# A change to a kernel

A Trainium2 kernel in Tile. Each change is traced through the code before it is run; then its result is given, and at the end why.

## The inputs

From the reference program:

~~~python
D_MODEL = 1024
BATCH = 1
SEQ = 2048
DEPTH = 1
CHUNK = 64
EXPAND = 2
E_A = EXPAND * D_MODEL // 2
E_B = EXPAND * D_MODEL // 2
A_GROUPS = 8
A_BLOCK = 128
B_GROUPS = 8
CONV_WIDTH = 31
PLE_DIM = 256
NORM_EPS = 1e-6
LN_EPS = 1e-5
N_IN = 3 * E_A + 3 * E_B + 2 * D_MODEL
SPLIT_IDX = [E_A, 2 * E_A, 3 * E_A, 3 * E_A + E_B, 3 * E_A + 2 * E_B,
             3 * E_A + 3 * E_B, 3 * E_A + 3 * E_B + D_MODEL]
kernel_name = "hybrid_gmlp_conformer_gated_trunk"
_drawn_inputs = setup_inputs
def setup_inputs(seed: int = 0) -> dict:
    key = jax.random.key(seed)
    ks = jax.random.split(key, 20)
    f32 = jnp.float32
    nrm = lambda k, shape, scale: jax.random.normal(k, shape, f32) * scale
    return {
        "x": nrm(ks[0], (BATCH, SEQ, D_MODEL), 1.0),
        "p": nrm(ks[1], (DEPTH, BATCH, SEQ, PLE_DIM), 1.0),
        "norm_g": 1.0 + nrm(ks[2], (DEPTH, D_MODEL), 0.05),
        "w_in": nrm(ks[3], (DEPTH, D_MODEL, N_IN), D_MODEL ** -0.5),
        "b_in": nrm(ks[4], (DEPTH, N_IN), 0.02),
        "a_ln_g": 1.0 + nrm(ks[5], (DEPTH, E_A), 0.05),
        "a_ln_b": nrm(ks[6], (DEPTH, E_A), 0.02),
        "a_ws": nrm(ks[7], (DEPTH, A_GROUPS, A_BLOCK, A_BLOCK), A_BLOCK ** -0.5),
        "a_bs": 1.0 + nrm(ks[8], (DEPTH, A_GROUPS, A_BLOCK), 0.1),
        "b_conv_w": nrm(ks[9], (DEPTH, CONV_WIDTH, E_B), CONV_WIDTH ** -0.5),
        "b_conv_b": nrm(ks[10], (DEPTH, E_B), 0.02),
        "b_gn_g": 1.0 + nrm(ks[11], (DEPTH, E_B), 0.05),
        "b_gn_b": nrm(ks[12], (DEPTH, E_B), 0.02),
        "w_pa": nrm(ks[13], (DEPTH, E_A, D_MODEL), E_A ** -0.5),
        "w_pb": nrm(ks[14], (DEPTH, E_B, D_MODEL), E_B ** -0.5),
        "w_out": nrm(ks[15], (DEPTH, D_MODEL, D_MODEL), D_MODEL ** -0.5),
        "ple_norm_g": 1.0 + nrm(ks[16], (DEPTH, D_MODEL), 0.05),
        "w_ple_gate": nrm(ks[17], (DEPTH, D_MODEL, D_MODEL), D_MODEL ** -0.5),
        "w_ple": nrm(ks[18], (DEPTH, PLE_DIM, D_MODEL), PLE_DIM ** -0.5),
        "final_g": 1.0 + nrm(ks[19], (D_MODEL,), 0.05),
    }
def setup_inputs(seed=0):
    import zlib
    import numpy as np
    out = dict(_drawn_inputs(seed))
    spreads = {}
    factors = {'b_in': 5.833,
     'a_ln_g': 6.916,
     'a_ln_b': 31.952,
     'a_bs': 3.316,
     'b_conv_b': 8.0,
     'b_gn_g': 5.645,
     'b_gn_b': 26.707,
     'ple_norm_g': 25.757}
    for name, (base, spread) in spreads.items():
        noise = np.random.default_rng([zlib.crc32(name.encode()), seed]).standard_normal(out[name].shape)
        drawn = base * np.exp(spread * noise) if base else spread * noise
        out[name] = __import__('jax').numpy.asarray(drawn.astype(out[name].dtype))
    for name, factor in factors.items():
        out[name] = (out[name] * factor).astype(out[name].dtype)
    return out
~~~

## The kernel

This version passes the check below.

~~~python
from contextlib import ExitStack
import concourse.bass as bass
import concourse.tile as tile
from concourse import mybir
from concourse._compat import with_exitstack
F32 = mybir.dt.float32
F32R = mybir.dt.float32r
AF = mybir.ActivationFunctionType
ALU = mybir.AluOpType
PSUM = bass.MemoryType.PSUM
P = 128
S = 2048
D = 1024
KT = D // P
TAPS = 31
HALO = TAPS - 1
PLE_K = 2
T = 512
NB = S // T
NT = T // P
RMS_EPS = 1e-6
LN_EPS = 1e-5
LATENCY, SAME = 130.0, {"dve": 60.0, "act": 60.0}
TABLE, DMA_NS, DMA_RATE = 1283.0, 2000.0, 360.0
WINDOW, GRACE, SWITCH = 1500, 50.0, 100
W = 2 * T
NS = S // W
WARM = 12
AHEAD, PACE = 12.0, (0.35, 0.35, 0.2, 0.65, 0.5)
LAG = (600, 600, 600, 600, 1000)
EARLY = 24
BUFS = {"B": 28, "c": 2, "d": 4, "w": 7, "r": 4, "s": 4, "a": 7, "n": 4}
ORDER = "G0 A0 z0 A1 G1 a0 b0 A2 z1 G2 a1 b1 A3 z2 G3 a2 b2 z3 a3 b3".split()
ORDER = [(o[0], int(o[1])) for o in ORDER]
PARTS = ("T1", "B11", "B22", "B21", "T2", "T3", "T4")
ALL = slice(0, T)
class Plan:
    def __init__(self, tc):
        self.tc = tc
        self.ops = []
        self.seen = {}
        self.rings = {}
        self.far = set()
        self.lag = 0
        self.rank = []
    def add(self, engine, ns, ins, out, *ins_, also=(), table=None):
        me, wait, tiles = len(self.ops), set(), set()
        aps = [(a, False) for a in ins_ if hasattr(a, "offset")] + [(a, True) for a in (out, *also)]
        for a, writes in aps:
            if a.space not in (bass.MemoryType.SB, PSUM) and a.name not in self.far:
                continue
            row = a.ap[0][0]
            first = a.offset % row
            last = first + sum(step * (n - 1) for step, n in a.ap[1:])
            past = self.seen.get(a.name)
            if past is None:
                past = self.seen[a.name] = []
                t = a.tensor
                self.rings.setdefault(t.tag, (t.tag_meta.bufs, []))[1].append(a.name)
            tiles.add(a.name)
            whole = a.space == PSUM
            over = [op for f, l, op, w in past if (w or writes) and (whole or (f <= last and first <= l))]
            wait.update(over)
            if writes:
                past[:] = [p for p in past if not (first <= p[0] and p[1] <= last)]
            past.append((first, last, me, writes))
        wait.discard(me)
        self.ops.append((engine, ns, ins, wait, tiles, table))
        self.rank.append(me + self.lag)
    def fix_order(self):
        ops, seq = self.ops, self.schedule()
        last = {}
        for i in seq:
            engine, many = ops[i][0], ops[i][2]
            for ins in many if isinstance(many, list) else [many]:
                if engine in last:
                    info = mybir.DependencyInfo(mybir.DependencyClass.NoSync, mybir.DependencyReason.DATA)
                    self.tc.add_manual_dep(ins.ins, last[engine], info, reason="plan")
                last[engine] = ins.ins.name
    def schedule(self):
        ops, rank = self.ops, self.rank
        n = len(ops)
        by_rank = sorted(range(n), key=lambda i: rank[i])
        users = [[] for _ in range(n)]
        left = [len(op[3]) for op in ops]
        for i, op in enumerate(ops):
            for p in op[3]:
                users[p].append(i)
        ring_of = {t: tag for tag, (_, ts) in self.rings.items() for t in ts}
        place = {t: k for _, ts in self.rings.values() for k, t in enumerate(ts)}
        uses = {}
        for op in ops:
            for t in op[4]:
                uses[t] = uses.get(t, 0) + 1
        opened = {tag: 0 for tag in self.rings}
        freed = {tag: [] for tag in self.rings}
        begun, last_use = set(), {}
        done = [0.0] * n
        cand = {e: set() for e in ("pe", "dve", "act", "dma")}
        ready = [0.0] * n
        for i in range(n):
            if not left[i]:
                cand[ops[i][0]].add(i)
        free = dict.fromkeys(cand, 0.0)
        table, order, oldest, gone = None, [], 0, [False] * n
        def slot(i):
            at = 0.0
            for t in ops[i][4]:
                if t in begun:
                    continue
                tag = ring_of[t]
                bufs = self.rings[tag][0]
                k = place[t]
                if opened[tag] != k:
                    return None
                if k >= bufs:
                    if len(freed[tag]) <= k - bufs:
                        return None
                    at = max(at, sorted(freed[tag])[k - bufs])
            return at
        while len(order) < n:
            while gone[by_rank[oldest]]:
                oldest += 1
            best = None
            for e, c in cand.items():
                picks = []
                for i in c:
                    if rank[i] > rank[by_rank[oldest]] + WINDOW:
                        continue
                    at = slot(i)
                    if at is not None:
                        picks.append((max(free[e], ready[i], at), i))
                if not picks:
                    continue
                t0 = min(picks)[0]
                near = [(t, i) for t, i in picks if t <= t0 + GRACE]
                start, i = min(near, key=lambda p: rank[p[1]] + (0 if ops[p[1]][5] in (None, table) else SWITCH))
                if best is None or start < best[0]:
                    best = (start, e, i)
            start, e, i = best
            ns = ops[i][1]
            if ops[i][5] not in (None, table) or isinstance(ops[i][2], list) and len(ops[i][2]) > 1:
                table = ops[i][5]
                ns += TABLE
            free[e] = start + ns
            done[i] = start + ns + (DMA_NS if e == "dma" else 0.0)
            cand[e].remove(i)
            gone[i] = True
            order.append(i)
            for t in ops[i][4]:
                if t not in begun:
                    begun.add(t)
                    opened[ring_of[t]] += 1
                uses[t] -= 1
                last_use[t] = max(last_use.get(t, 0.0), done[i] + LATENCY)
                if not uses[t]:
                    freed[ring_of[t]].append(last_use[t])
            for u in users[i]:
                same = ops[u][0] == e
                ready[u] = max(ready[u], done[i] + (SAME.get(e, 0.0) if same else LATENCY))
                left[u] -= 1
                if not left[u]:
                    cand[ops[u][0]].add(u)
        return order
class Sup:
    def __init__(self, s):
        self.s = s
        self.tok = slice(s * W, (s + 1) * W)
        self.at, self.raw, self.bv = {}, None, {}
        self.gu, self.sz, self.sg, self.hc = {}, {}, {}, {}
class Block:
    def __init__(self, i):
        self.i, self.s, self.h = i, i // 2, slice(i % 2 * T, i % 2 * T + T)
        self.tok = slice(i * T, (i + 1) * T)
        self.r = None
@with_exitstack
def hybrid_trunk_kernel(
    ctx, tc, x, xT, pT, w_s, w_v, w_pa, w_pa2, w_pb, w_pb2, w_out, w_pg, w_ple, wsT, bs, vecs, b_in, b_v, conv_w, consts, outT
):
    nc = tc.nc
    pe = nc.tensor
    cst = ctx.enter_context(tc.tile_pool(name="cst", bufs=1))
    sb = ctx.enter_context(tc.tile_pool(name="sb", bufs=1))
    psp = ctx.enter_context(tc.tile_pool(name="psp", bufs=1, space=PSUM))
    far = ctx.enter_context(tc.tile_pool(name="far", bufs=1, space=bass.MemoryType.DRAM))
    plan = Plan(tc)
    def tt(out, a, b, op):
        plan.add("dve", out.free_size() / 0.96 + 152, nc.vector.tensor_tensor(out, a, b, op), out, a, b)
    def stt(out, a, s, b, op0, op1):
        ins = nc.vector.scalar_tensor_tensor(out, a, s, b, op0, op1)
        plan.add("dve", out.free_size() / 0.96 + (152 if isinstance(s, float) else 211), ins, out, a, s, b)
    def ts(out, a, s0, s1, op0, op1=ALU.bypass):
        ins = nc.vector.tensor_scalar(out, a, s0, s1, op0, op1)
        plan.add("dve", out.free_size() / (0.96 if a.space == PSUM or out.free_size() < 256 else 1.92) + 170, ins, out, a, s0, s1)
    def ac(out, a, func, **kw):
        both = func == AF.Ln
        load = [nc.scalar.preload_act_table_set("natural_log_exp_and_others")] if both else []
        ins = nc.scalar.copy(out, a) if func == AF.Copy and not kw else nc.scalar.activation(out, a, func, **kw)
        table = None if func in (AF.Copy, AF.Identity, AF.Square) else AF.Ln if func == AF.Exp else func
        ns = out.free_size() / 1.2 + (163 if a.space == PSUM else 195) + 97 * sum(not isinstance(v, float) for v in kw.values())
        extra = [kw["accum_out"]] if "accum_out" in kw else []
        plan.add("act", ns, load + [ins], out, a, kw.get("bias"), kw.get("scale"), also=extra, table=table)
    def mm(out, lhsT, rhs, start, stop, **kw):
        n = rhs.free_size() / 2.4
        ns = 4 * n + 9 if rhs.dtype == F32 else n + 13.5
        plan.add("pe", ns, pe.matmul(out, lhsT=lhsT, rhs=rhs, start=start, stop=stop, **kw), out, lhsT, rhs)
    def words(a):
        return a.bitcast(F32) if a.dtype == F32R else a
    def dma(out, a):
        ns = 4 * P * out.free_size() / DMA_RATE
        plan.add("dma", ns, nc.sync.dma_start(words(out), words(a)), out, a)
    def memset(out, value):
        plan.add("dve", out.free_size() / 1.92 + 129, nc.vector.memset(out, value), out)
    def ring(tag, shape, dt=F32):
        return sb.tile([P, *shape], dt, name=tag, tag=tag, bufs=BUFS[tag])
    def work(dt=F32):
        return ring("a", [T], dt)
    class Tiles(list):
        pass
    def slots(n, dt=F32R):
        four = [[ring("B", [2, T], dt) for _ in range(n)] for _ in range(KT // 2)]
        out = []
        for i in range(n):
            out.append(Tiles(four[k // 2][i][:, k % 2, :] for k in range(KT)))
            out[i].tiles = [f[i] for f in four]
        return out
    def psum(tag="ps", bufs=6):
        return psp.tile([P, T], F32, name=tag, tag=tag, bufs=bufs)
    def dram(name, shape):
        t = far.tile([P, *shape], F32, name=name, tag=name)
        plan.far.add(t.name if hasattr(t, "name") else t[:].name)
        return t
    zero = work(F32R)
    memset(words(zero), 0.0)
    for _ in range(WARM):
        ps = psum()
        mm(ps, zero[:, :P], zero, True, True)
    eps = cst.tile([P, 2], F32, name="eps")
    memset(eps[:, 0:1], RMS_EPS)
    memset(eps[:, 1:2], LN_EPS)
    vec = cst.tile([P, 8, KT], F32, name="vec")
    g_x, g_aln, b_aln, b_cv, g_gn, b_gn, g_pl, g_fi = (vec[:, i, :] for i in range(8))
    half = cst.tile([P, 3, KT], F32, name="half")
    con = cst.tile([P, 2, P], F32, name="con")
    ident, o1024 = con[:, 0, :], con[:, 1, :]
    conr = cst.tile([P, 2, P], F32R, name="conr")
    centre, o128 = conr[:, 0, :], conr[:, 1, :]
    bi = cst.tile([P, 64], F32, name="bi")
    ws = cst.tile([P, KT, P], F32, name="ws")
    bt = cst.tile([P, KT, P], F32, name="bt")
    cw = cst.tile([P, KT, TAPS], F32, name="cw")
    shapes = {"xs": [3, 2 * NT], "bst": [2 * NT, 2, 6], "mv": [2 * NT, 2], "vs": [3, 2 * NT]}
    small = {k: cst.tile([P, *v], F32, name=k) for k, v in shapes.items()}
    def load_vectors():
        dma(vec, vecs)
    def load_constants():
        for i, g in enumerate((g_pl, g_fi)):
            ts(half[:, i, :], g, -0.5, None, ALU.mult)
        ts(half[:, 2, :], b_aln, float(D), None, ALU.mult)
        dma(con, consts[:, 0:2, :])
    def load_more_constants():
        con2 = work()[:, : 2 * P].rearrange("p (c i) -> p c i", i=P)
        dma(con2, consts[:, 2:4, :])
        ac(conr, con2, AF.Copy)
        dma(bi, b_in)
        dma(cw, conv_w)
        none = work()[:, : KT * HALO].rearrange("p (g i) -> p g i", i=HALO)
        memset(none, 0.0)
        dma(glu[:, :, :HALO], none)
    def setup_mixer():
        dma(ws, wsT)
        dma(bt, bs.partition_broadcast(P))
        memset(ws[64:128, :, 0:64], 0.0)
        for c in range(2):
            ps = psum()
            mm(ps, o1024, ws[:, 4 * c : 4 * c + 4, :], True, True)
            pv = ps.rearrange("p (g i) -> p g i", i=P)
            for j in range(4):
                g = 4 * c + j
                stt(bt[:, g, :], pv[:, j, :], half[:, 2, g : g + 1], bt[:, g, :], ALU.mult, ALU.add)
    kept_w = {}
    ple = dram("ple", [KT, S])
    part_a = dram("part_a", [KT, S])
    glu = dram("glu", [KT, HALO + S])
    far_of = [{k: dram(f"{k}{s}", [KT, W]) for k in ("V", "ya", "yb", "ga", "gb", "zb")} for s in range(NS)]
    for k in ("ya", "yb"):
        far_of[1][k + "sum"] = dram(k + "sum", [KT // 2, 4, T])
    far_of[1]["m"] = dram("m", [KT, W])
    def split(hi, lo, src):
        ac(hi, src, AF.Copy)
        tt(lo, src, words(hi), ALU.subtract)
    def load_w(w, n, keep=False, stay=False, use=True):
        shape = list(w.shape[1:])[1:]
        if stay:
            hi, lo = (ring("B", [2, T], F32R).rearrange("p c (k i) -> p (c k) i", i=P) for _ in range(2))
        else:
            hi, lo = ring("w", shape, F32R), ring("w", shape, F32R)
        kept = kept_w.get((w.name, n))
        if kept and use:
            for t, d in zip((hi, lo), kept):
                dma(t, d)
            return hi, lo
        raw = ring("r", shape)
        dma(raw, w[n])
        split(hi, lo, raw)
        if keep:
            kept = kept_w[w.name, n] = [dram(f"{w.name}_{n}{p}", shape) for p in "hl"]
            for t, d in zip((hi, lo), kept):
                dma(d, t)
        return hi, lo
    def load_units(s, w, pairs, keep=True):
        got = [[] for _ in pairs]
        if (w.name, pairs[0], 0) in kept_w:
            for i in range(7):
                for n, g in zip(pairs, got):
                    g.append(ring("w", [2, KT // 2, P], F32R))
                    dma(g[i], kept_w[w.name, n, i])
            return got
        src = []
        for n in pairs:
            raw = [ring("r", [2, T]) for _ in range(2)]
            for i in range(2):
                dma(raw[i], w[n, i].rearrange("p (c i) -> p c i", i=T))
            a21, a11, a22, a12 = raw[0][:, 0, :], raw[0][:, 1, :], raw[1][:, 0, :], raw[1][:, 1, :]
            src.append({"a21": a21, "a11": a11, "a22": a22, "a12": a12})
        def total(out, a, b):
            for q in src:
                q[out] = ring("s", [T])
                tt(q[out], q[a], q[b], ALU.add)
        total("s1", "a21", "a22")
        total("s2", "a11", "s1")
        for i, name in enumerate(("s1", "a11", "s4", "a12", "s2", "s3", "a22")):
            if name == "s4":
                total("s4", "a12", "s2")
            if name == "s3":
                total("s3", "a11", "a21")
            for n, q, g in zip(pairs, src, got):
                t = ring("w", [2, KT // 2, P], F32R)
                flat = t.rearrange("p c k i -> p c (k i)")
                split(flat[:, 0, :], flat[:, 1, :], q[name])
                g.append(t)
                if keep:
                    d = kept_w[w.name, n, i] = dram(f"{w.name}{n}_{i}", [2, KT // 2, P])
                    dma(d, t)
        return got
    def product(w, xh, xl, h=ALL):
        hi, lo = w
        ps = psum()[:, h]
        most = list(range(KT - 2))
        order = [(a, k) for k in most for a in "hm"] + [("l", k) for k in most] + [(a, k) for k in (KT - 2, KT - 1) for a in "hml"]
        for j, (a, k) in enumerate(order):
            mm(ps, (lo if a == "l" else hi)[:, k, :], (xl if a == "m" else xh)[k][:, h], j == 0, j == 3 * KT - 1)
        return ps
    def part(ps, w, x, start):
        n = KT // 2
        order = [(a, k) for k in range(n) for a in "hm"] + [("l", k) for k in range(n)]
        for j, (a, k) in enumerate(order):
            wk, xk = w[:, int(a == "l"), k, :], x[int(a == "m")][k]
            mm(ps, wk, xk, start and j == 0, j == 3 * n - 1, skip_group_check=True)
    def parts_of_unit(w, X):
        s1, a11, s4, a12, s2, s3, a22 = w
        e = psum()
        part(e, s1, X["T1"], True)
        p5 = work()
        ac(p5, e, AF.Copy, scale=-1.0)
        yield
        a = psum()
        part(a, a11, X["B11"], True)
        b = psum()
        ac(b, a, AF.Copy, scale=-1.0)
        yield
        part(e, s4, X["B22"], False)
        yield
        part(a, a12, X["B21"], False)
        yield
        part(b, s2, X["T2"], False)
        u2 = work()
        ac(u2, b, AF.Copy)
        tt(u2, e, u2, ALU.subtract)
        yield
        part(b, s3, X["T3"], False)
        tt(p5, b, p5, ALU.add)
        yield
        part(b, a22, X["T4"], False)
        return {(0, 0): a, (0, 1): u2, (1, 0): b, (1, 1): p5}
    def units(ws, X):
        todo, out = [parts_of_unit(w, X) for w in ws], {}
        while len(out) < len(ws):
            for i, u in enumerate(todo):
                try:
                    next(u)
                except StopIteration as end:
                    out[i] = end.value
        return [out[i] for i in range(len(ws))]
    def unit(w, X):
        return units([w], X)[0]
    def activated(got, func, n0):
        out = {}
        for (q, h), src in got.items():
            dst = src if src.space != PSUM else work()
            ac(dst, src, func, bias=bi[:, n0 + q : n0 + q + 1])
            out[q, h] = dst
        return out
    def rsqrt(v, e, out, h=ALL, t=None, y=None):
        if t is None:
            t, y = work()[:, h], work()[:, h]
        ac(t, v, AF.Ln, bias=eps[:, e : e + 1])
        ac(y, t, AF.Exp, scale=-0.5)
        ac(t, y, AF.Square)
        stt(t, v, (RMS_EPS, LN_EPS)[e], t, ALU.add, ALU.mult)
        stt(out, t, 3.0, y, ALU.subtract, ALU.mult)
    def rsqrt_small(v, e, out, tmp):
        ac(tmp, v, AF.Ln, bias=eps[:, e : e + 1])
        ac(out, tmp, AF.Exp, scale=-0.5)
        tt(tmp, out, out, ALU.mult)
        stt(tmp, v, (RMS_EPS, LN_EPS)[e], tmp, ALU.add, ALU.mult)
        stt(out, tmp, 3.0, out, ALU.subtract, ALU.mult)
        ts(out, out, -0.5, None, ALU.mult)
    def add_square(acc, src, first, sq):
        if first:
            ac(acc, src, AF.Square)
            return
        ac(sq, src, AF.Square)
        tt(acc, acc, sq, ALU.add)
    def p_split(i):
        b = blocks[i]
        b.ph, b.pl = (ring("d", [PLE_K, T], F32R) for _ in range(2))
        for k in range(PLE_K):
            p = work()
            dma(p, pT[:, k, b.tok])
            split(b.ph[:, k, :], b.pl[:, k, :], p)
    def st_ple(i, c, w):
        hi, lo = w
        b = blocks[i]
        for j in range(4):
            ps = psum()
            for k in range(PLE_K):
                wh, wl = hi[:, 2 * j + k, :], lo[:, 2 * j + k, :]
                mm(ps, wh, b.ph[:, k, :], k == 0, False)
                mm(ps, wh, b.pl[:, k, :], False, False)
                mm(ps, wl, b.ph[:, k, :], False, k == PLE_K - 1)
            t = work()
            ac(t, ps, AF.Copy)
            dma(ple[:, 4 * c + j, b.tok], t)
    def x_square(b, t):
        b.xs = small["xs"]
        xt = ring("r", [D])
        dma(xt, x[b.s * W + t * P : b.s * W + (t + 1) * P, :])
        ac(xt, xt, AF.Square, accum_out=b.xs[:, 0, t : t + 1])
    def x_rms(b, h):
        c = slice(h * NT, h * NT + NT)
        v, r, tmp = (b.xs[:, i, c] for i in range(3))
        ts(v, v, 1.0 / D, None, ALU.mult)
        rsqrt_small(v, 0, r, tmp)
    def x_spread(b, h):
        if h == 1:
            b.rx = ring("r", [2, T])
        ps, dg = psum(), work()
        for t in range(NT):
            r = b.xs[:, 1, h * NT + t : h * NT + t + 1]
            ts(dg[:, t * P : (t + 1) * P], ident, r, float(D), ALU.mult, ALU.mult)
        mm(ps, o1024, dg, True, True)
        ac(b.rx[:, h, :], ps, AF.Copy)
    def put(b, name, k, src):
        hi, lo = b.at[name]
        split(hi[k], lo[k], src)
    def x_raw(b, k):
        if k == 0:
            b.raw = slots(2)
        hi, lo = b.raw
        for kt in (k, 4 + k):
            xt = work()
            dma(xt, xT[:, kt, b.tok.start + T : b.tok.stop])
            ac(hi[kt], xt, AF.Copy, scale=g_x[:, kt : kt + 1])
            stt(lo[kt], xt, g_x[:, kt : kt + 1], words(hi[kt]), ALU.mult, ALU.subtract)
    def x_quarters(b, k):
        names = ("B11", "B21", "T1", "T2", "T3", "T4", "B22")
        for n in names:
            if k % 2 == 0:
                two = [ring("B", [2, T], F32R) for _ in range(2)]
                for hl, t in zip(b.at.setdefault(n, ([], [])), two):
                    hl.extend(t[:, i, :] for i in range(2))
        x1, x2 = (ring("r", [2, T]) for _ in range(2))
        for xt, kt in ((x1, k), (x2, 4 + k)):
            dma(xt, xT[:, kt, b.tok].rearrange("p (c i) -> p c i", i=T))
            stt(xt, xt, g_x[:, kt : kt + 1], b.rx, ALU.mult, ALU.mult)
        b11, b12, b21, b22 = x1[:, 0, :], x1[:, 1, :], x2[:, 0, :], x2[:, 1, :]
        put(b, "B11", k, b11)
        put(b, "B21", k, b21)
        tt(b11, b11, b12, ALU.subtract)
        put(b, "T1", k, b11)
        tt(b11, b22, b11, ALU.add)
        put(b, "T2", k, b11)
        tt(b12, b12, b22, ALU.subtract)
        put(b, "T3", k, b12)
        tt(b21, b21, b11, ALU.subtract)
        put(b, "T4", k, b21)
        put(b, "B22", k, b22)
    def st_v(b, h, j, w):
        c, kk = divmod(j, 4)
        hi, lo = w
        if kk == 0:
            b.vps, b.bst = [psum() for _ in range(NT)], small["bst"]
            if h == 1:
                b.bv[c] = ring("s", [T])
                dma(b.bv[c], b_v[c * T : (c + 1) * T].partition_broadcast(P))
        for k in range(2):
            kt = kk + 4 * k
            two = [x[kt] for x in b.raw] if h == 1 else [x[kk] for x in b.at[f"B{k + 1}1"]]
            for t in range(NT):
                hs, ls = (a[:, t * P : (t + 1) * P] for a in two)
                mm(b.vps[t], hs, hi[:, k, :], kt == 0, False)
                mm(b.vps[t], ls, hi[:, k, :], False, False)
                mm(b.vps[t], hs, lo[:, k, :], False, kt == KT - 1)
        if kk == 3:
            for t in range(NT):
                v = work()
                if h == 1:
                    r = b.xs[:, 1, h * NT + t : h * NT + t + 1]
                    stt(v, b.vps[t], r, b.bv[c], ALU.mult, ALU.add)
                else:
                    tt(v, b.vps[t], b.bv[c], ALU.add)
                ac(v, v, AF.Gelu_apprx_tanh)
                st = b.bst[:, h * NT + t, c, :]
                plan.add("dve", 682, nc.vector.bn_stats(st, v), st, v)
                dma(far_of[b.s]["V"][:, h * NT + t, c * T : (c + 1) * T], v)
    def v_rms(b):
        b.mv = mv = small["mv"]
        b.vs = s = small["vs"]
        for t in range(2 * NT):
            plan.add("dve", 80, nc.vector.bn_aggr(mv[:, t, :], b.bst[:, t]), mv[:, t, :], b.bst[:, t])
        ts(s[:, 0, :], mv[:, :, 1], 1.0, None, ALU.mult)
        rsqrt_small(s[:, 0, :], 1, s[:, 1, :], s[:, 2, :])
        stt(s[:, 2, :], mv[:, :, 0], -1.0, s[:, 1, :], ALU.mult, ALU.mult)
    def v_group(b, g):
        v = ring("r", [2 * NT, P])
        dma(v, far_of[b.s]["V"][:, :, g * P : (g + 1) * P])
        for t in range(2 * NT):
            ac(v[:, t, :], v[:, t, :], AF.Identity, scale=b.vs[:, 1, t : t + 1], bias=b.vs[:, 2, t : t + 1])
        return v
    def put_y(y, b, name, g, h):
        dma(far_of[b.s][name][:, g, h * T : (h + 1) * T], y)
    def st_u(b, j, w):
        b.gu[j] = activated(unit(w, b.at), AF.Gelu_apprx_tanh, 2 * j)
    def st_za(b, j, w):
        vs = [v_group(b, 2 * j + q) for q in range(2)]
        sz = activated(unit(w, b.at), AF.Silu, 16 + 2 * j)
        gu = b.gu.pop(j)
        for (q, h), z in sz.items():
            g = 2 * j + q
            pm = psum()
            for t in range(NT):
                mm(pm[:, t * P : (t + 1) * P], vs[q][:, h * NT + t, :], ws[:, g, :], t == 0, True, skip_group_check=True)
            u = gu[q, h]
            tt(z, z, u, ALU.mult)
            y3, p3 = (a.rearrange("p (t i) -> p t i", i=P) for a in (u, pm))
            stt(y3, p3, g_aln[:, g : g + 1], bt[:, g : g + 1, :].broadcast_to([P, NT, P]), ALU.mult, ALU.add)
            tt(u, u, z, ALU.mult)
            put_y(u, b, "ya", g, h)
    def st_keep(b, j, w, func, n0, name):
        keep_unit(b, j, unit(w, b.at), func, n0, name)
    def keep_unit(b, j, got, func, n0, name):
        for (q, h), t in activated(got, func, n0 + 2 * j).items():
            dma(far_of[b.s][name][:, 2 * j + q, h * T : (h + 1) * T], t)
        done.add((name, b.s, j))
    def st_gate(b, j, w):
        b.sg[j] = activated(unit(w, b.at), AF.Sigmoid, 32 + 2 * j)
    def st_ab(b, j, w):
        got, sg = unit(w, b.at), b.sg.pop(j)
        for (q, h), src in got.items():
            g = 2 * j + q
            t = sg[q, h]
            stt(t, src, bi[:, 24 + g : 25 + g], t, ALU.add, ALU.mult)
            at = HALO + b.s * W + h * T
            dma(glu[:, g, at : at + T], t)
        for q in range(2):
            conv(b, 2 * j + q)
    behind = []
    done = {None}
    def more(n=10**6):
        for i in range(n):
            if not behind or behind[0][1] not in done:
                return i
            behind.pop(0)[0]()
        return n
    def conv(b, g):
        a, hcs = [], []
        def load():
            hc = ring("c", [HALO + W])
            hcs.append(hc)
            dma(hc, glu[:, g, b.s * W : b.s * W + W + HALO])
        def tap(j):
            def go():
                plan.lag = LAG[pace.now]
                if j == 0:
                    a.extend(ring("d", [W]) for _ in range(2))
                src, dst, s = hcs[0][:, j : j + W], a[j % 2], cw[:, g, j : j + 1]
                if j == 0:
                    ac(dst, src, AF.Identity, bias=b_cv[:, g : g + 1], scale=s)
                elif j == 1:
                    ac(dst, src, AF.Copy, scale=s)
                else:
                    stt(dst, src, s, dst, ALU.mult, ALU.add)
                plan.lag = 0
            return go
        def mean():
            tt(a[0], a[0], a[1], ALU.add)
        def centred(h):
            c, sq = (t[:, h * T : (h + 1) * T] for t in a)
            hi, lo = ring("n", [T], F32R), ring("n", [T], F32R)
            split(hi, lo, c)
            xc = centred.xc = psum("pq", 2)
            mm(xc, centre, hi, True, False)
            mm(xc, centre, lo, False, True)
            ac(sq, xc, AF.Square)
            hi, lo = ring("n", [T], F32R), ring("n", [T], F32R)
            split(hi, lo, sq)
            var = centred.var = psum("pq", 2)
            mm(var, o128, hi, True, False)
            mm(var, o128, lo, False, True)
        def sums():
            plan.lag = LAG[pace.now]
            y_sums(b, "yb", g - KT // 2)
            plan.lag = 0
        def finish_b(h):
            y, t = (t[:, h * T : (h + 1) * T] for t in a)
            rsqrt(centred.var, 1, y, t=t, y=y)
            stt(y, centred.xc, -0.5, y, ALU.mult, ALU.mult)
            ac(y, y, AF.Silu, bias=b_gn[:, g : g + 1], scale=g_gn[:, g : g + 1])
            z = ring("n", [T])
            dma(z, far_of[b.s]["zb"][:, g, h * T : (h + 1) * T])
            tt(z, y, z, ALU.mult)
            put_y(z, b, "yb", g, h)
        behind.insert(max(0, len(behind) - EARLY), (load, None))
        behind.extend([(f, None) for f in [tap(j) for j in range(TAPS)] + [mean]])
        for h in range(2):
            behind.extend([(lambda h=h: centred(h), None), (lambda h=h: finish_b(h), ("zb", b.s, g // 2))])
        if b.s and g >= KT // 2:
            behind.append((sums, None))
    def y_sums(b, name, k):
        x1, x2 = (ring("r" if name == "ya" else "d", [2, T]) for _ in range(2))
        for t, kt in ((x1, k), (x2, 4 + k)):
            dma(t, far_of[b.s][name][:, kt, :].rearrange("p (c i) -> p c i", i=T))
        b11, b12, b21, b22 = x1[:, 0, :], x1[:, 1, :], x2[:, 0, :], x2[:, 1, :]
        tt(b11, b11, b12, ALU.subtract)
        tt(b12, b12, b22, ALU.subtract)
        tt(b22, b22, b11, ALU.add)
        tt(b21, b21, b22, ALU.subtract)
        for i, t in enumerate((x1, x2)):
            dma(far_of[b.s][name + "sum"][:, k, 2 * i : 2 * i + 2, :], t)
    def split_load(hi, lo, src):
        t = ring("d", [2, T])
        dma(t, src)
        split(hi, lo, t)
    def y_part(b, name, part):
        b.y = {} if not hasattr(b, "y") else b.y
        sums = {"T1": 0, "T3": 1, "T4": 2, "T2": 3}
        for k in (0, 2):
            if part in sums:
                src = far_of[b.s][name + "sum"][:, k : k + 2, sums[part], :]
            else:
                kt, h = 4 * (part[1] == "2") + k, T * (part[2] == "2")
                src = far_of[b.s][name][:, kt : kt + 2, h : h + T]
            two = [ring("B", [2, T], F32R) for _ in range(2)]
            split_load(*two, src)
            for hl, t in zip(b.y.setdefault((name, part), ([], [])), two):
                hl.extend(t[:, i, :] for i in range(2))
    def y_parts(b, name):
        for p in PARTS:
            y_part(b, name, p)
    def found(b, name):
        return {p: b.y[name, p] for p in PARTS}
    def gate_tile(b, name, n):
        t = work()
        dma(t, far_of[b.s][name][:, n, b.h])
        return t
    def y_load(b, name):
        b.y = {} if not hasattr(b, "y") else b.y
        b.y[name] = hi, lo = slots(2)
        for k in range(KT):
            t = work()
            dma(t, far_of[b.s][name][:, k, b.h])
            split(hi[k], lo[k], t)
    def st_pa(b, n, w):
        t = gate_tile(b, "ga", n)
        tt(t, product(w, *b.y["ya"]), t, ALU.mult)
        dma(part_a[:, n, b.tok], t)
    def st_pa2(b, js, ws):
        for j, got in zip(js, units(ws, found(b, "ya"))):
            for (q, h), src in got.items():
                n, i = 2 * j + q, blocks[2 * b.s + h]
                t = gate_tile(i, "ga", n)
                tt(t, src, t, ALU.mult)
                dma(part_a[:, n, i.tok], t)
    def m_load(b):
        b.mh, b.ml = slots(2)
        for k in (0, 2, 4):
            split_load(b.mh.tiles[k // 2], b.ml.tiles[k // 2], far_of[b.s]["m"][:, k : k + 2, b.h])
    def st_pb(b, n, w):
        if n == 0:
            b.mh, b.ml = slots(2)
        t, m = gate_tile(b, "gb", n), work()
        dma(m, part_a[:, n, b.tok])
        tt(t, product(w, *b.y["yb"]), t, ALU.mult)
        tt(t, m, t, ALU.add)
        split(b.mh[n], b.ml[n], t)
    def st_pb2(b, js, ws):
        for j, got in zip(js, units(ws, found(b, "yb"))):
            for q, h in ((0, 1), (1, 1), (0, 0), (1, 0)):
                src, n, i = got[q, h], 2 * j + q, blocks[2 * b.s + h]
                t, m = gate_tile(i, "gb", n), work()
                dma(m, part_a[:, n, i.tok])
                tt(t, src, t, ALU.mult)
                tt(t, m, t, ALU.add)
                if n < 6:
                    dma(far_of[b.s]["m"][:, n, i.h], t)
                else:
                    split(i.mh[n], i.ml[n], t)
    def st_out(b, n, w, h=ALL, first=None):
        first = n == 0 if first is None else first
        xt = work()[:, h]
        dma(xt, xT[:, n, b.i * T + h.start : b.i * T + h.stop])
        if first and h.start == 0:
            (b.X,) = slots(1, F32)
            b.xnh, b.xnl = slots(2)
            b.ss, b.r = ring("s", [T]), None
        x1 = b.X[n][:, h]
        tt(x1, product(w, b.mh, b.ml, h), xt, ALU.add)
        add_square(b.ss[:, h], x1, first, xt)
    def rms(b, h=ALL, bank=("ps", 6)):
        if b.r is None:
            b.r = ring("s", [T])
        ps = psum(*bank)[:, h]
        mm(ps, o1024, b.ss[:, h], True, True)
        rsqrt(ps, 0, b.r[:, h], h)
    def x1_norm(b, k, h=ALL):
        t = work()[:, h]
        stt(t, b.X[k][:, h], half[:, 0, k : k + 1], b.r[:, h], ALU.mult, ALU.mult)
        split(b.xnh[k][:, h], b.xnl[k][:, h], t)
    def st_pgate(b, n, w, h=ALL, p=None):
        first = n == 0
        if p is None:
            p = work()
            dma(p, ple[:, n, b.tok])
        s = work()[:, h]
        ac(s, product(w, b.xnh, b.xnl, h), AF.Sigmoid)
        x2 = b.X[n][:, h]
        tt(s, s, p, ALU.mult)
        tt(x2, x2, s, ALU.add)
        add_square(b.ss[:, h], x2, first, s)
    def finish(b, k, h=ALL):
        o = b.X[k][:, h]
        stt(o, o, half[:, 1, k : k + 1], b.r[:, h], ALU.mult, ALU.mult)
        if k % 2:
            dma(outT[:, k - 1 : k + 1, b.i * T + h.start : b.i * T + h.stop], b.X.tiles[k // 2][:, :, h])
    blocks = [Block(i) for i in range(NB)]
    sups = [Sup(s) for s in range(NS)]
    seq = []
    def do(f, *a):
        seq.append((0.0, None, lambda w: f(*a)))
    def std(w, n, f, *a):
        b = a[0]
        late = w in (w_out, w_pg)
        keep, use = late and b.i == 0, not (late and b.s)
        seq.append((5.5, lambda: load_w(w, n, keep, use=use), lambda got: f(*a, got)))
    def two(b, n0, j, f, *more):
        seq.append((19.1, lambda: load_units(b.s, w_s, [n0 // 2 + j])[0], lambda got: f(b, j, got, *more)))
    def pair(load, run):
        seq.append((19.1, load, run))
        seq.append((19.1, None, lambda w: None))
    def mix(products, rest):
        n = len(products) - 2
        for j, p in enumerate(products):
            std(*p)
            for r in rest[max(0, j - 1) * len(rest) // n : j * len(rest) // n]:
                do(*r)
    def v_items(b, h):
        return [(w_v, j, st_v, b, h, j) for j in range(8)]
    def ple_of(i, c, w):
        if w:
            ple_w[c] = w
        st_ple(i, c, ple_w[c])
    ple_w = {}
    def front(b, first, then):
        def G(j):
            two(b, 32, j, st_gate)
            two(b, 24, j, st_ab)
        def A(j):
            two(b, 0, j, st_u)
            two(b, 16, j, st_za)
        def zb(j):
            two(b, 40, j, st_keep, AF.Silu, 40, "zb")
        def ga(j):
            two(b, 48, j, st_keep, AF.Sigmoid, 48, "ga")
        def gb(j):
            two(b, 56, j, st_keep, AF.Sigmoid, 56, "gb")
        square = [(x_square, b, t) for t in range(2 * NT)]
        rms, spread = ([(f, b, h) for h in range(2)] for f in (x_rms, x_spread))
        quarters = [(x_quarters, b, k) for k in range(4)]
        if first:
            beside = [square[4:6], square[6:], rms[1:], [], square[:2] + spread[1:], square[2:4], rms[:1] + [(p_split, 0)], [(p_split, 1)]]
            for j, v in enumerate(v_items(b, 1)):
                if j < 4:
                    do(x_raw, b, j)
                if j == 1:
                    do(load_constants)
                std(*v)
                for e in beside[j]:
                    do(*e)
            do(load_more_constants)
            for j in range(2 * NB):
                i, c = divmod(j, 2)
                seq.append((5.5, (lambda c=c: load_w(w_ple, c)) if i == 0 else None, lambda got, i=i, c=c: ple_of(i, c, got)))
                if j == 0:
                    do(*spread[0])
                if c:
                    do(*quarters[i])
                    if i + 2 < NB:
                        do(p_split, i + 2)
            for j in range(8):
                seq.append((5.5, lambda j=j: load_w(w_v, j, True), lambda got, j=j: st_v(b, 0, j, got)))
            do(setup_mixer)
        else:
            for j, v in enumerate(v_items(b, 1)):
                std(*v)
                if j == 0:
                    do(*spread[0])
                if j >= 4:
                    do(*quarters[j - 4])
            mix(v_items(b, 0), [])
        do(v_rms, b)
        if not first:
            do(pace, 3)
        for f, j in ORDER:
            if (f, j) == ORDER[-1]:
                do(*then)
            dict(G=G, A=A, z=zb, a=ga, b=gb)[f](j)
            if not first and (f, j) in (("z", 1), ("z", 2)):
                do(y_sums, b, "ya", 2 * j - 2)
                do(y_sums, b, "ya", 2 * j - 1)
    def part_a_of(s, rest):
        both = blocks[2 * s : 2 * s + 2]
        for j in range(KT):
            us = 11.0
            seq.append((us, lambda j=j: load_w(w_pa, j), lambda got, j=j: [st_pa(i, j, got) for i in both]))
            for r in rest[j * len(rest) // KT : (j + 1) * len(rest) // KT]:
                do(*r)
    def part_a_of2(b, rest0, rest1):
        for js, rest in (([0, 1], rest0), ([2, 3], rest1)):
            for r in rest:
                do(*r)
            if js[0] == 0:
                pair(lambda js=js: load_units(b.s, w_pa2, js, False), lambda ws, js=js: st_pa2(b, js, ws))
            else:
                pair(lambda js=js: load_units(b.s, w_pa2, js, False), lambda ws, js=js: st_pa2(b, js, ws))
    def back(s, then):
        b, i1, i0 = sups[s], *blocks[2 * s : 2 * s + 2]
        if s == 0:
            i0, i1 = i1, i0
            for n in range(KT):
                std(w_pb, n, st_pb, i0, n)
                if n == 4:
                    do(y_load, i1, "yb")
            for n in range(KT):
                std(w_pb, n, st_pb, i1, n)
        else:
            pair(lambda: load_units(s, w_pb2, [0, 1], False), lambda ws: st_pb2(b, [0, 1], ws))
            for j in (2, 3):
                if j == 3:
                    do(m_load, i0)
                    do(m_load, i1)
                seq.append((19.1, lambda j=j: load_units(s, w_pb2, [j], False), lambda ws, j=j: st_pb2(b, [j], ws)))
        for n in range(KT):
            std(w_out, n, st_out, i0, n)
        mix([(w_out, n, st_out, i1, n) for n in range(KT)], [(rms, i0)] + [(x1_norm, i0, k) for k in range(KT)])
        mix([(w_pg, n, st_pgate, i0, n) for n in range(KT)], [(rms, i1)] + [(x1_norm, i1, k) for k in range(KT)])
        rest = [(rms, i0)] + [(finish, i0, k) for k in range(KT)]
        if then:
            mix([(w_pg, n, st_pgate, i1, n) for n in range(KT)], then[:3] + rest + then[3:4])
            return [(rms, i1, ALL, ("pq", 2))] + [(finish, i1, k) for k in range(KT)] + then[4:]
        held = {}
        def last(n, h):
            def run(w):
                held[n] = w or held[n]
                if n % 2 == 0 and w:
                    held["p"] = ring("d", [2, T])
                    dma(held["p"], ple[:, n : n + 2, i1.tok])
                p = held.setdefault((n, "p"), held["p"][:, n % 2, :])
                st_pgate(i1, n, held[n], h, p[:, h])
            return run
        halves = [slice(0, T // 2), slice(T // 2, T)]
        for n in range(KT):
            seq.append((2.9, lambda n=n: load_w(w_pg, n, stay=n < 6, use=False), last(n, halves[0])))
            if n == 2:
                do(rms, i0)
        rest = [(finish, i0, k) for k in range(KT)]
        rest[4:4] = [(rms, i1, halves[0])]
        for n in range(KT):
            seq.append((2.9, None, last(n, halves[1])))
            for r in rest[n * len(rest) // KT : (n + 1) * len(rest) // KT]:
                do(*r)
        do(rms, i1, halves[1])
        for h in halves:
            for k in range(KT):
                do(finish, i1, k, h)
    def y_both(s, name):
        for i in blocks[2 * s : 2 * s + 2]:
            y_load(i, name)
    def pace(i):
        pace.now = i
    pace(0)
    do(load_vectors)
    front(sups[0], True, (y_both, 0, "ya"))
    b = sups[1]
    early = [(x_square, b, t) for t in (4, 5, 6, 7)] + [(x_rms, b, 1)] + [(x_raw, b, k) for k in range(4)]
    do(pace, 1)
    part_a_of(0, early + [(x_square, b, t) for t in range(4)] + [(x_rms, b, 0), (x_spread, b, 1)])
    do(pace, 2)
    front(sups[1], False, (y_load, blocks[0], "yb"))
    do(pace, 4)
    rest = back(0, [(y_part, sups[1], "ya", p) for p in PARTS])
    part_a_of2(sups[1], rest, [(lambda: more(),), (y_parts, sups[1], "yb")])
    back(1, [])
    got, ahead, at = {}, 0, 0.0
    due = 0.0
    for j, (us, load, run) in enumerate(seq):
        while ahead < len(seq) and (ahead <= j or at < (AHEAD if j > 12 else 6.0)):
            n, ld, _ = seq[ahead]
            if callable(ld):
                got[ahead] = ld()
            elif ld == "same":
                got[ahead] = next(got[k] for k in range(ahead - 1, -1, -1) if k in got)
            at += n
            ahead += 1
        run(got.get(j))
        at -= us
        due += us * PACE[pace.now]
        due -= more(int(due))
        if not behind:
            due = 0.0
    plan.fix_order()
def kernel(**inputs):
    import numpy as np
    import concourse.bacc as bacc
    from concourse.bass_utils import run_bass_kernel_spmd
    def arr(name):
        return np.asarray(inputs[name])
    def wtiles(w):
        k, n = w.shape
        return w.reshape(k // P, P, n // P, P).transpose(2, 1, 0, 3)
    def cols(v):
        return v.reshape(-1, P).T
    x = arr("x")[0]
    p = arr("p")[0, 0]
    w_in = arr("w_in")[0]
    names = ["norm_g", "a_ln_g", "a_ln_b", "b_conv_b", "b_gn_g", "b_gn_b", "ple_norm_g"]
    eye = np.eye(P, dtype=np.float32)
    one = np.ones((P, P), np.float32)
    def pairs(w):
        n = w.shape[1] // P // 2
        w = w.reshape(2, 4, P, n, 2, P).transpose(3, 0, 2, 4, 1, 5)[:, :, :, ::-1]
        return w.reshape(n, 2, P, D)
    arrays = {
        "x": x,
        "xT": x.reshape(S, KT, P).transpose(2, 1, 0),
        "pT": p.reshape(S, PLE_K, P).transpose(2, 1, 0),
        "w_s": pairs(w_in),
        "w_v": w_in[:, D : 2 * D].reshape(2, 4, P, 2, 512).transpose(3, 1, 2, 0, 4).reshape(8, P, 2, 512),
        "w_pa": wtiles(arr("w_pa")[0]),
        "w_pa2": pairs(arr("w_pa")[0]),
        "w_pb": wtiles(arr("w_pb")[0]),
        "w_pb2": pairs(arr("w_pb")[0]),
        "w_out": wtiles(arr("w_out")[0]),
        "w_pg": wtiles(arr("w_ple_gate")[0]),
        "w_ple": arr("w_ple")[0].reshape(2, P, 2, 4, P).transpose(2, 1, 3, 0, 4).reshape(2, P, 8, P),
        "wsT": arr("a_ws")[0].transpose(2, 0, 1),
        "bs": arr("a_bs")[0],
        "vecs": np.stack([cols(arr(n)[0]) for n in names] + [cols(arr("final_g"))], axis=1),
        "b_in": cols(arr("b_in")[0]),
        "b_v": arr("b_in")[0, D : 2 * D],
        "conv_w": arr("b_conv_w")[0].reshape(TAPS, KT, P).transpose(2, 1, 0),
        "consts": np.stack([eye, one / D, eye - one / P, one / P], axis=1),
    }
    arrays = {k: np.ascontiguousarray(v) for k, v in arrays.items()}
    nc = bacc.Bacc("TRN2", target_bir_lowering=False, num_devices=1, dynamic_dma_scratch_size=1024)
    args = [
        nc.dram_tensor(k, v.shape, mybir.dt.from_np(v.dtype), kind="ExternalInput").ap() for k, v in arrays.items()
    ]
    args.append(nc.dram_tensor("outT", (P, KT, S), F32, kind="ExternalOutput").ap())
    with tile.TileContext(nc) as tc:
        hybrid_trunk_kernel(tc, *args)
    r = run_bass_kernel_spmd(nc, [arrays], core_ids=[0])
    return r.results[0]["outT"].transpose(2, 1, 0).reshape(1, S, D)
~~~

## The check

Each version is built for the chip and then run in the instruction-level simulator with its race detector on. The run must end, and the outputs must be finite and agree with the reference within bounds. A version can fail by a data race, a semaphore race, a deadlock, NaN or inf, wrong values, a read of memory that it has not written, or a refusal by the build. The simulator fills memory that was never written with NaN and refuses most reads of bytes that still belong to an earlier tile. Tile gives a tile its slot at its first write; tiles of one tag take their slots in the order in which the code first writes them, while other ready work may be reordered; a deadlock over slots is found when the kernel is built. The race detector takes semaphore waits and drains, with what follows from them, as order. Queue order serves between TensorE's matmuls and transposes, except in the row-tile case below; on another engine it does not order a compute instruction's write after an earlier compute instruction's read, whatever the distance. It also counts as data races, when nothing orders them, two engines on one PSUM bank and 32-partition quadrant, reads included; two matmuls from different row tiles of one tiling mode into one bank and quadrant; and two Pool instructions in which different Q7 cores both read or both write the same 16 partitions, the cores being counted from each operand's start partition. A wait on an engine's compute instruction covers its earlier compute instructions. Most reads of SBUF or PSUM bytes last written under another tensor's name are refused, padding included.

## Change 1, to the kernel above

~~~diff
--- before.py
+++ after.py
@@ -192,14 +192,18 @@
     def ts(out, a, s0, s1, op0, op1=ALU.bypass):
         ins = nc.vector.tensor_scalar(out, a, s0, s1, op0, op1)
         plan.add("dve", out.free_size() / (0.96 if a.space == PSUM or out.free_size() < 256 else 1.92) + 170, ins, out, a, s0, s1)
-    def ac(out, a, func, **kw):
-        both = func == AF.Ln
+    def ac(out, a, func, loaded=False, **kw):
+        both = func == AF.Ln and not loaded
         load = [nc.scalar.preload_act_table_set("natural_log_exp_and_others")] if both else []
         ins = nc.scalar.copy(out, a) if func == AF.Copy and not kw else nc.scalar.activation(out, a, func, **kw)
         table = None if func in (AF.Copy, AF.Identity, AF.Square) else AF.Ln if func == AF.Exp else func
         ns = out.free_size() / 1.2 + (163 if a.space == PSUM else 195) + 97 * sum(not isinstance(v, float) for v in kw.values())
         extra = [kw["accum_out"]] if "accum_out" in kw else []
         plan.add("act", ns, load + [ins], out, a, kw.get("bias"), kw.get("scale"), also=extra, table=table)
+    def load_ln():
+        ins = nc.scalar.preload_act_table_set("natural_log_exp_and_others")
+        plan.ops.append(("act", 0.0, ins, {len(plan.ops) - 1}, set(), AF.Ln))
+        plan.rank.append(len(plan.rank))
     def mm(out, lhsT, rhs, start, stop, **kw):
         n = rhs.free_size() / 2.4
         ns = 4 * n + 9 if rhs.dtype == F32 else n + 13.5
@@ -401,10 +405,10 @@
             ac(dst, src, func, bias=bi[:, n0 + q : n0 + q + 1])
             out[q, h] = dst
         return out
-    def rsqrt(v, e, out, h=ALL, t=None, y=None):
+    def rsqrt(v, e, out, h=ALL, t=None, y=None, loaded=False):
         if t is None:
             t, y = work()[:, h], work()[:, h]
-        ac(t, v, AF.Ln, bias=eps[:, e : e + 1])
+        ac(t, v, AF.Ln, loaded, bias=eps[:, e : e + 1])
         ac(y, t, AF.Exp, scale=-0.5)
         ac(t, y, AF.Square)
         stt(t, v, (RMS_EPS, LN_EPS)[e], t, ALU.add, ALU.mult)
@@ -455,7 +459,7 @@
     def x_spread(b, h):
         if h == 1:
             b.rx = ring("r", [2, T])
-        ps, dg = psum(), work()
+        ps, dg = psum("pq", 2), work()
         for t in range(NT):
             r = b.xs[:, 1, h * NT + t : h * NT + t + 1]
             ts(dg[:, t * P : (t + 1) * P], ident, r, float(D), ALU.mult, ALU.mult)
@@ -480,7 +484,10 @@
                 two = [ring("B", [2, T], F32R) for _ in range(2)]
                 for hl, t in zip(b.at.setdefault(n, ([], [])), two):
                     hl.extend(t[:, i, :] for i in range(2))
-        x1, x2 = (ring("r", [2, T]) for _ in range(2))
+        if b.s == 0 and k % 2:
+            x1, x2 = (ring("c", [HALO + W])[:, :W].rearrange("p (c i) -> p c i", i=T) for _ in range(2))
+        else:
+            x1, x2 = (ring("r", [2, T]) for _ in range(2))
         for xt, kt in ((x1, k), (x2, 4 + k)):
             dma(xt, xT[:, kt, b.tok].rearrange("p (c i) -> p c i", i=T))
             stt(xt, xt, g_x[:, kt : kt + 1], b.rx, ALU.mult, ALU.mult)
@@ -727,12 +734,14 @@
         x1 = b.X[n][:, h]
         tt(x1, product(w, b.mh, b.ml, h), xt, ALU.add)
         add_square(b.ss[:, h], x1, first, xt)
-    def rms(b, h=ALL, bank=("ps", 6)):
+    def rms(b, h=ALL, bank=("ps", 6), last=None):
         if b.r is None:
             b.r = ring("s", [T])
         ps = psum(*bank)[:, h]
-        mm(ps, o1024, b.ss[:, h], True, True)
-        rsqrt(ps, 0, b.r[:, h], h)
+        mm(ps, o1024, b.ss[:, h], True, last is None)
+        if last is not None:
+            mm(ps, o1024, last, False, True)
+        rsqrt(ps, 0, b.r[:, h], h, loaded=last is not None and h.start > 0)
     def x1_norm(b, k, h=ALL):
         t = work()[:, h]
         stt(t, b.X[k][:, h], half[:, 0, k : k + 1], b.r[:, h], ALU.mult, ALU.mult)
@@ -744,9 +753,15 @@
             dma(p, ple[:, n, b.tok])
         s = work()[:, h]
         ac(s, product(w, b.xnh, b.xnl, h), AF.Sigmoid)
+        if n == KT - 1 and h is not ALL and h.start:
+            load_ln()
         x2 = b.X[n][:, h]
         tt(s, s, p, ALU.mult)
         tt(x2, x2, s, ALU.add)
+        if n == KT - 1 and h is not ALL:
+            ac(s, x2, AF.Square)
+            b.last = s
+            return
         add_square(b.ss[:, h], x2, first, s)
     def finish(b, k, h=ALL):
         o = b.X[k][:, h]
@@ -811,7 +826,7 @@
             for j in range(2 * NB):
                 i, c = divmod(j, 2)
                 seq.append((5.5, (lambda c=c: load_w(w_ple, c)) if i == 0 else None, lambda got, i=i, c=c: ple_of(i, c, got)))
-                if j == 0:
+                if j == 2:
                     do(*spread[0])
                 if c:
                     do(*quarters[i])
@@ -894,12 +909,12 @@
             if n == 2:
                 do(rms, i0)
         rest = [(finish, i0, k) for k in range(KT)]
-        rest[4:4] = [(rms, i1, halves[0])]
+        rest[4:4] = [(lambda: rms(i1, halves[0], last=i1.last),)]
         for n in range(KT):
             seq.append((2.9, None, last(n, halves[1])))
             for r in rest[n * len(rest) // KT : (n + 1) * len(rest) // KT]:
                 do(*r)
-        do(rms, i1, halves[1])
+        do(lambda: rms(i1, halves[1], last=i1.last))
         for h in halves:
             for k in range(KT):
                 do(finish, i1, k, h)
@@ -924,7 +939,7 @@
     got, ahead, at = {}, 0, 0.0
     due = 0.0
     for j, (us, load, run) in enumerate(seq):
-        while ahead < len(seq) and (ahead <= j or at < (AHEAD if j > 12 else 6.0)):
+        while ahead < len(seq) and (ahead <= j or at < (AHEAD if j > 12 else 5.0)):
             n, ld, _ = seq[ahead]
             if callable(ld):
                 got[ahead] = ld()
~~~

### Trace

1. The hunks in order.
   - `ac` gains `loaded`, which suppresses the table preload, and `load_ln` adds a bare preload to `plan.ops` and `plan.rank`.
   - `rsqrt` passes `loaded` to its Ln call.
   - `x_spread` takes its PSUM tile from tag `pq` (2 banks) instead of `ps` (6 banks).
   - `x_quarters` takes x1 and x2 from ring `c` when `b.s == 0` and k is odd, otherwise from ring `r`.
   - `rms` gains `last`, a second matmul into the same PSUM tile.
   - `st_pgate`, for n = 7 in the half form, writes the square to `s`, stores it as `b.last` and returns.
   - In `front`, first branch, `do(*spread[0])` moves from `j == 0` to `j == 2`.
   - In `back(1)` the two `rms` calls become lambdas with `last=i1.last`.
   - The early prefetch threshold falls from 6.0 to 5.0.

2. `ac` and `load_ln`. The call `ac(t, v, AF.Ln, loaded, bias=...)` fills the fourth positional parameter. Other callers pass scale, bias and accum_out by keyword, so nothing lands there by accident. `load_ln` appends one op and one rank, so the two lists stay equally long. Its wait set `{len(plan.ops) - 1}` is evaluated before the append, so it names the preceding op, the Sigmoid ACTIVATE just added. `fix_order` accepts a single instruction through `many if isinstance(many, list) else [many]`. The empty tile set suits the loop `for t in ops[i][4]`. No circular wait comes from here.

3. Can Exp or Ln then run with a missing table? `loaded` is true only for `h.start > 0`, the final rms, and the preload is queued after the last half's Sigmoid. Square and Copy carry `table = None`. The Trainium skill says the compiler normally places a load before any activation that needs one. No wrong-table fault is shown by the printed lines.

4. `x_spread` in `pq`. The tag holds 2 banks next to 6 of `ps`, 8 in all, and that tag was already in use by `centred`. The tile is [128, 512] fp32, which is 2 KiB, one bank. One matmul with start and stop, then one ScalarE copy, uses it; the bank count stays the same.

5. `x_quarters` in ring `c`. The tile is `[HALO + W]` = 30 + 1024 floats, and `[:, :W]` rearranged to [2, 512] is fully written by the DMA before the multiply reads it. Two tiles are opened per odd k, `BUFS["c"]` is 2, so k = 1 fills both slots and k = 3 waits until k = 1's uses end. Those uses are DVE and ScalarE work ending with the B22 split, with no dependence on a later `c` tile. The first `conv` load comes later in program order. That ring cannot block itself.

6. The moved `do(*spread[0])`: who writes `b.rx` before the first read? The list `spread` is `[(x_spread, b, 0), (x_spread, b, 1)]`. `spread[1:]` sits in `beside[4]`, so the h = 1 call runs first, allocates `b.rx = ring("r", [2, T])`, and writes only `b.rx[:, 1, :]` through `ac(b.rx[:, h, :], ps, AF.Copy)`. Half 0 is written only by `spread[0]`.

7. Running the loop `for j in range(2 * NB)` by hand, NB = 4.
   - j = 0: i = 0, c = 0. A ple item is appended. The test `j == 2` is false and `if c` is false.
   - j = 1: i = 0, c = 1. A ple item is appended. `j == 2` is false. `if c` is true, so `do(*quarters[0])` is appended, then `do(p_split, 2)`.
   - j = 2: i = 1, c = 0. A ple item, then `do(*spread[0])`.
   - j = 3: `quarters[1]`; j = 5: `quarters[2]`; j = 7: `quarters[3]`.
   
   In the earlier version `spread[0]` was appended at j = 0, ahead of `quarters[0]` at j = 1. Now `quarters[0]` precedes `spread[0]`.

8. What `quarters[0]` reads: `stt(xt, xt, g_x[:, kt : kt + 1], b.rx, ALU.mult, ALU.mult)` reads all 2 × 512 columns of `b.rx`. Columns 512 to 1023 come from `spread[1]`. Columns 0 to 511 have no earlier write in program order. Items of `seq` are run in list order by `run(got.get(j))`, and nothing else calls `x_spread(b, 0)` for `sups[0]`.

9. Could scheduling put `spread[0]`'s copy first after all? In `Plan.add` a later writer collects earlier overlapping accesses when `(w or writes)`; `spread[0]`'s ACTIVATE writes columns 0 to 511, which the two earlier `stt` ops read. It therefore waits for those reads, and Tile records the same write-after-read. The order read, then write, holds on every schedule.

10. What do those bytes hold? `b.rx` comes from ring `r` with 4 slots. Tiles opened in that ring earlier are the `w_v` raws (4 KiB each, `[2, T]`) and the `x_square` tiles (`[D]`, 4 KiB each). Before `spread[1]` these include at least five raws for j = 0 to 4 and the squares 4, 5, 6, 7, 0 and 1, eleven tiles in four slots. The slot given to `b.rx` was already filled in both halves under another tile's name. The read of columns 0 to 511 thus meets bytes last written under an earlier tensor's name, which is refused. NaN would need a virgin slot, so the bytes are stale and not empty.

11. Does the build stop before that? `b.rx` holds one `r` slot from `spread[1]` to `quarters[3]`; `quarters[0]` takes two more and the fourth serves the loads. The reversed order adds only a wait of the late writer on an earlier reader, so no cycle is formed. The threshold 5.0 loads one 5.5 item ahead instead of two, and `ahead <= j` still forces each load before its run.

12. Supergroup 1 is different: there `if j == 0: do(*spread[0])` is kept and quarters start at j = 4, so its reads follow both writes.

13. The `last` path. `b.ss` holds squares n = 0 to 6 and `i1.last` the seventh. `rest[4]` runs in the second loop at n = 4, since 4·9//8 = 4 and 5·9//8 = 5, before n = 7 replaces `b.last`. The first half's `s` stays live past n = 0 to 4 of the second half, five `a` tiles, six with itself, within 7. The accumulating pair is start, then stop. This closes.

14. Weighing: the table, bank, ring and accumulation edits hold up. The moved spread leaves `quarters[0]` reading half of `b.rx` before its only writer, on every schedule and early in the run. The forecast is a refused read of bytes belonging to an earlier tile; if the slot's bytes were instead admitted, wrong or NaN values would follow.

Verdict before the run: it reads memory that it has not written, or goes out of bounds (chance of passing: 3 in 100).

### Result

The version read memory that it had not written, or went out of bounds.

~~~text
RuntimeError: Attempt to read data for sbuf tensor r_396 (id: 72) accessed memory that's potentially conflicting with
  - r_390 (line 219, id: 70)
~~~

## Trying a fix

Steps 6 to 10 found it: r_396 is likely `b.rx`, read by `quarters[0]` before `spread[0]` writes its first half; r_390 is the earlier `r` tile still owning those bytes. A repair must write that half before j = 1's quarter. Supergroup 1 already does.

~~~diff
--- before.py
+++ after.py
@@ -827,5 +827,5 @@
                 i, c = divmod(j, 2)
                 seq.append((5.5, (lambda c=c: load_w(w_ple, c)) if i == 0 else None, lambda got, i=i, c=c: ple_of(i, c, got)))
-                if j == 2:
+                if j == 1:
                     do(*spread[0])
                 if c:
~~~

At j = 1 the spread is appended just before `quarters[0]`, so both halves of `b.rx` are written before its first read, while the spread still comes later than at first. Its `pq` tile has no earlier user there, and ring `c` is still free for quarters 1 and 3. The remaining risk is a fault hidden later, in the early table load or the two-matmul `rms`; both appear sound on the printed lines. Chance of passing: 88 in 100.

The patched version passed the check.

The pass confirms that putting `spread[0]` ahead of `quarters[0]` cures the fault; on a chip the patched version was not run. It gives up one of the change's two trips of delay. Moving the quarters later instead would, by the code, also remove this fault (not run). The forecast's "no earlier user there" is false: `spread[1]` opens a `pq` tile earlier, harmless with two slots. The other hunks passed only together.

## Why change 1 failed

The deciding rule is in the check: most reads of bytes that still belong to an earlier tile are refused, and the read here is one of them. Before the change, `if j == 0: do(*spread[0])` stood ahead of the first quarter, so both halves of `b.rx` were written before the whole tile was read.

A chip would also be harmed: by the code, half of the x tiles in `quarters[0]` would be scaled by stale bytes, giving wrong values (not run).

The trace in hindsight. Steps 6 to 10 decided it. Step 13 has a slip: it calls the square for n = 7 the seventh, but n = 0 to 6 are already seven squares, so it is the eighth; nothing rests on it. Step 10 called the bytes stale and not empty; the message, naming an older tile, bears that out. The failing run said nothing of the table preload, the `pq` bank, ring `c` or the `last` matmul; the patched version passed with all of them in place, and no second fault showed.

To carry over. When a list of deferred calls is reordered, run the loop's first trips by hand and check that every part of a tile written in pieces, here both halves of `b.rx`, is written before the first call that reads that part.
